# A change to a kernel

A Trainium2 kernel in raw Bass. Each change is traced through the code before it is run; then its result is given, and at the end why.

## The inputs

From the reference program:

~~~python
D_MODEL = 1024
BATCH = 1
SEQ = 256
DEPTH = 2
DEC_BATCH = 8
DEC_SEQ = 8
PAST_LEN = 1024
PAGE_SIZE = 128
BRANCH_W = 512
N_BRANCH = 4
A_HEADS = 4
A_DK = 128
A_DV = 128
B_HEADS = 8
B_Q_RANK = 384
B_KV_RANK = 256
B_NOPE = 64
B_ROPE = 32
B_VDIM = 64
C_CH = 512
C_WIDTH = 31
D_HEADS = 4
D_DK = 128
D_DV = 128
FFN_HIDDEN = -(-8 * D_MODEL // (3 * 256)) * 256
CHUNK = 128
Q_BLOCK = 128
ROPE_BASE = 10000.0
LN_EPS = 1e-5
RMS_EPS = 1e-6
DEEPNORM_ALPHA = (2 * DEPTH) ** 0.25
DEEPNORM_BETA = (8 * DEPTH) ** -0.25
CACHE_W = B_KV_RANK + B_ROPE
IN_SIZES = (A_HEADS * A_DK, A_HEADS * A_DK, A_HEADS * A_DV, A_HEADS * A_DV, A_HEADS, A_HEADS,
            B_Q_RANK, B_KV_RANK, B_ROPE,
            2 * C_CH,
            D_HEADS * D_DK, D_HEADS * D_DK, D_HEADS * D_DV, D_HEADS * D_DV,
            N_BRANCH * D_MODEL)
IN_OFFSETS = tuple(int(o) for o in np.cumsum(IN_SIZES)[:-1])
N_IN = int(sum(IN_SIZES))
A_F_OFFSET = IN_OFFSETS[4]
~~~

The reference program's inputs, by name, type and shape:

~~~text
x_prompt: float32 [1, 256, 1024]
x_sample: float32 [8, 8, 1024]
cache_mla: float32 [2, 80, 128, 288]
state_mlstm_C: float32 [2, 8, 4, 128, 128]
state_mlstm_n: float32 [2, 8, 4, 128]
state_mlstm_m: float32 [2, 8, 4]
state_conv: float32 [2, 8, 30, 512]
state_ret: float32 [2, 8, 4, 128, 128]
page_table: int32 [8, 8]
c_prompt: float32 [1, 1024]
c_sample: float32 [8, 1024]
w_ada: float32 [2, 1024, 6144]
b_ada: float32 [2, 6144]
w_in: float32 [2, 1024, 9896]
b_in: float32 [2, 9896]
mla_q_norm: float32 [2, 384]
mla_w_uq: float32 [2, 384, 768]
mla_kv_norm: float32 [2, 256]
mla_w_uk: float32 [2, 256, 8, 64]
mla_w_uv: float32 [2, 256, 8, 64]
conv_w: float32 [2, 31, 512]
conv_b: float32 [2, 512]
conv_ln_g: float32 [2, 512]
conv_ln_b: float32 [2, 512]
w_branch: float32 [2, 4, 512, 1024]
w_out: float32 [2, 1024, 1024]
ln1_g: float32 [2, 1024]
ln1_b: float32 [2, 1024]
w_ffn1: float32 [2, 1024, 2816]
w_ffn3: float32 [2, 1024, 2816]
w_ffn2: float32 [2, 2816, 1024]
ln2_g: float32 [2, 1024]
ln2_b: float32 [2, 1024]
~~~

## The kernel

This version passes the check below. Parts that the changes do not touch are left out, as marked.

~~~python
from contextlib import ExitStack
import numpy as np
import concourse.bass as bass
from concourse import mybir
from concourse.alu_op_type import AluOpType as ALU
F32 = mybir.dt.float32
F32R = mybir.dt.float32r
I32 = mybir.dt.int32
ACT = mybir.ActivationFunctionType
AX = mybir.AxisListType.X
P = 128
D_MODEL, SEQ, DEPTH, NB, TS, PAST, PAGE = 1024, 256, 2, 8, 8, 1024, 128
NS = NB * TS
T = SEQ + NS
KC = D_MODEL // P
H = 4
BH, NOPE, ROPE, VD = 8, 64, 32, 64
QR, KVR = 384, 256
# ... lines 19 to 24 left out
LN_EPS, RMS_EPS = 1e-5, 1e-6
QSCALE = P ** -0.5
BSCALE = (NOPE + ROPE) ** -0.5
# ... lines 28 to 37 left out
for _n, _w in (("aq", 512), ("ak", 512), ("av", 512), ("ao", 512), ("ai", 4), ("af", 4), ("bq", QR), ("bkv", KVR),
               ("bkr", ROPE), ("ca", CCH), ("cg", CCH), ("dq", 512), ("dk", 512), ("dv", 512), ("dg", 512),
               ("gates", 4 * D_MODEL)):
# ... lines 41 to 51 stand in the diff
    for _h in (0, 4):
        BLOCKS += [("in", f"g{_n}_{_h}", f"g{_n}_{_h + 1}"), ("in", f"g{_n}_{_h + 2}", f"g{_n}_{_h + 3}"), ("branch", _n, _h)]
# ... lines 54 to 61 left out
BLOCKS += [("in", "g1_6", "g1_7")]
BLOCKS += [("branch", 1, 0), ("branch", 1, 4)]
FFN = [("ffn", j) for j in range(FT)] + [("ffn2", i) for i in range(11)]
BLOCKS += [("out", i) for i in range(4)] + FFN[:1] + [("ada", 20)] + FFN[1:2] + [("ada", 23)] + FFN[2:] + STAGED
# ... lines 66 to 76 stand in the diff
        if _more and _b[0] == "ffn2" and _b[1] - 1 in ADA_BEHIND:
            ORDER.append((_l + 1, ("ada", ADA_BEHIND[_b[1] - 1])))
    if _more:
        ORDER += [(_l + 1, ("ada", 8)), (_l + 1, ("in", "small", "kv0")), (_l + 1, ("ada", 9))]
# ... lines 81 to 86 left out
SM = {}
# ... lines 88 to 91 left out
NSM = _at
# ... lines 93 to 101 left out
def constants():
# ... lines 103 to 153 left out
    c["eps"] = np.tile(np.array([[LN_EPS, RMS_EPS, 1.0, 0.0]], f), (P, 1))
# ... lines 155 to 163 left out
class Counts:
    def __init__(self, nc, ctx, known):
        self.nc, self.ctx, self.known = nc, ctx, known
        self.sems, self.value, self.total = {}, {}, {}
        self.waited, self.last = {}, {}
        self.layer = 0
# ... lines 170 to 173 left out
    def ev(self, name, label, by=1, layer=None):
        key = name, self.layer if layer is None else layer, label
        self.total[name] = self.total.get(name, 0) + by
        assert key not in self.value, key
        self.value[key] = self.total[name]
        self.last[name.split("_")[0]] = (name, self.total[name])
        return self.sem(name), by
    def at(self, name, label, layer=None):
        return self.sem(name), self.known[name, self.layer if layer is None else layer, label] if self.known else 1
    def times(self, name, each, layer=None):
        return self.sem(name), each * ((self.layer if layer is None else layer) + 1)
def decoder_program(nc, a, known):
    ctx = ExitStack()
    with ctx:
# ... lines 188 to 193 left out
        C = Counts(nc, ctx, known)
        ev, at, times = C.ev, C.at, C.times
# ... lines 196 to 201 left out
        def cs(name):
            o, n = CAT[name]
            return const[:, o:o + n]
        ident, gather = cs("ident"), cs("gather")
        ones = cs("causal")[:, P:2 * P]
        smallw = sb("smallw", [P, NSM])
# ... lines 208 to 229 left out
        stats = sb("stats", [P, 128])
# ... lines 231 to 253 left out
        grow = part(6 * T, dict(r=6, t=T), "r t", start=hh0)[0:4]
# ... lines 255 to 297 left out
        banks = {}
# ... lines 299 to 302 left out
        def landed(eng, block, layer=None):
# ... lines 304 to 313 left out
        with nc.Block() as block:
            block_end = {}
            @block.tensor
            def _(pe):
                zi, mi, turned = [0], [0], [0] * DEPTH
                zfree, mfree = [None] * 3, [None] * 4
                def bank(kind, name, freed_by, layer=None):
                    layer = C.layer if layer is None else layer
                    i, frees, tiles = (zi, zfree, zps) if kind == "z" else (mi, mfree, mps)
                    n = i[0] % len(tiles)
                    i[0] += 1
                    if frees[n]:
                        pe.wait_ge(*at(*frees[n]))
                    frees[n] = (*freed_by, layer)
                    banks[layer, name] = tiles[n]
                    return tiles[n]
                def weights(want, layer=None):
                    g = landed(pe, want, layer)
                    return g, ring[:, g % RING, :]
                def last_use(g, sem, name, layer=None):
                    block_end[g] = (sem, name, C.layer if layer is None else layer)
                for C.layer in range(DEPTH):
# ... lines 336 to 421 left out
                    def in_tiles(names, free, first=False, fill=(None, None)):
                        q = SPLIT.index(("in",) + names)
                        n, _ = weights(("in",) + names)
                        if first and C.layer:
                            opening_pair(q, n, names, free)
                            last_use(n, "pe_z", names[1])
                            return
                        for j, name in enumerate(names):
                            if first and j == 0:
                                opening_tile(q, n, name, free[j])
                            else:
                                split_tile(q, n, j, name, free[j], uhi, ulo)
                            if j == 1:
                                last_use(n, "pe_z", name)
                            if fill[j]:
                                fill[j]()
                    def turn(p, layer=None):
# ... lines 439 to 445 stand in the diff
                    def condition(i, layer, ks=range(KC)):
                        if ("ada", i) in STAGED:
                            pe.wait_ge(*times("in_staged", 16 * len(STAGED), layer))
                            n, w = None, staged["ada", i]
                        else:
                            n, w = weights(("ada", i), layer)
                        ps = banks[layer, ("ada", i)] if ks.start else bank("m" if layer and i < 8 or i >= 22 else "z", ("ada", i), ("act_mod", i), layer)
                        for k in ks:
                            g = 32 * (k % 4)
                            last = nc.tensor.matmul(ps[g:g + 32, 0:256], siluc[:, k, :], w[:, k * 256:(k + 1) * 256], start=k < 4, stop=k >= 4)
                        if ks.stop < KC:
                            return
                        last.then_inc(*ev("pe_z", ("ada", i), layer=layer))
                        if n is not None:
                            last_use(n, "pe_z", ("ada", i), layer)
                    def ada(a0, a1, through=True, layer=None):
                        layer = C.layer if layer is None else layer
                        for i in range(a0, a1):
                            condition(i, layer)
                            if i % 2 == 0 and turned[layer] < i:
                                turn(i // 2 - 1, layer)
                        if through:
                            turn(a1 // 2 - 1, layer)
# ... lines 469 to 481 left out
                    group("m", "kr_swap", ("dve_b", "kr t2"), [(cs("swapB")[64:96, 64:96], krz[64:96, :])], lambda ps: ps[64:96, 0:T])
                    pe.wait_ge(*at("act_b", ("sq", 1)))
                    group("m", "rms_kv", ("act_b", "std kv"), [(ones, sq5[:, k, :]) for k in range(2)])
                    def rms_bq():
# ... lines 486 to 495 stand in the diff
                    last_use(n, "pe_z", ("uq", 5))
                    pe.wait_ge(*at("dve_b", ("ckv", 1)))
                    ps = bank("m", "ckvT", ("act_q", "ckvtok"))
# ... lines 499 to 508 left out
                    pe.wait_ge(*times("in_wuv", 16))
# ... lines 510 to 521 left out
                    def prompt_scores(h):
                        if h == 0:
                            pe.wait_ge(*at("dve_q", "qpes"))
                            pe.wait_ge(*at("pool_k", "kpe all"))
                            pe.wait_ge(*at("dve_q", ("kodd", 3)))
                        for i in range(2):
                            group("m", ("ps", h, i), ("dve_pa", ("s", h, i)), [(q96[0:96, h, i * P:(i + 1) * P], k96[0:96, h, 0:(i + 1) * P])],
                                  lambda ps: ps[:, 0:(i + 1) * P])
                    def prompt_values(h):
                        for i in range(2):
                            pe.wait_ge(*at("dve_pa", ("norm", h, i)))
                            ps = bank("m", ("ppT", h, i), ("act_pa", ("ppT", h, i)))
                            for k in range(i + 1):
                                last = nc.tensor.transpose(ps[:, k * P:(k + 1) * P], pp[:, i, k * P:(k + 1) * P], ident)
                            last.then_inc(*ev("pe_m", ("ppT", h, i)))
                    def prompt_out(h):
                        if h == 0:
                            pe.wait_ge(*at("act_q", ("vlat", 1)))
                        o = 64 * (h % 2)
                        ps = bank("m", ("po", h), ("act_pa", ("yb", h)))
                        pe.wait_ge(*at("act_pa", ("ppT", h, 1)))
                        s = ppT[:, h % 2, :]
                        nc.tensor.matmul(ps[o:o + 64, 0:SEQ], vlat[:, 0, h * VD:(h + 1) * VD], s[:, 0:SEQ], start=True, stop=False)
                        nc.tensor.matmul(ps[o:o + 64, P:SEQ], vlat[:, 1, h * VD:(h + 1) * VD], s[:, SEQ:SEQ + P], start=False,
# ... lines 546 to 565 stand in the diff
                            if t == 0:
                                pe.wait_ge(*at("dve_dk" if X == "d" and s == "k" else f"act_{X}", (X + s, 3)))
                            ps = bank("m", (X, s + "T", t), (f"act_{X}t" if s == "k" else f"dve_{X}t", (s, t)))
# ... lines 569 to 571 left out
                    def scores(X, h):
                        if h == 0:
                            pe.wait_ge(*at("dve_a" if X == "a" else "dve_dk", (X + "q", 3)))
# ... lines 575 to 781 left out
                        def go():
                            if b >= 1:
                                sample_back(b - 1)
                            if b < NB:
                                sample_turn(b)
                            if b == CONV_NORM:
                                channel_sum("conv var", sqc, 4, ("act_cy", ("sq", 3)), ("act_cy", "std"))
                        return go
                    def at_the_end(b):
                        def go():
                            if b < NB:
                                sample_values(b)
                            else:
                                sample_out()
# ... lines 796 to 812 left out
                        return nc.tensor.matmul(banks[C.layer, ("strips", which)][g:g + 32, 0:T], ones[:, 0:32], u[:, k, :], start=k < 4, stop=k >= 4)
# ... lines 814 to 906 left out
                    def early_sums(j):
# ... lines 908 to 915 left out
                        elif j == 11:
                            pe.wait_ge(*at("act_n", ("strips", 2)))
                            group("m", ("mean", 2), ("dve_r", ("mu", 2, KC - 2)), [(gather, std[:])])
                    def last_sums():
# ... lines 920 to 933 stand in the diff
                            i = d * FT + j
# ... lines 935 to 954 left out
            def _(sp):
# ... lines 956 to 995 left out
                for g, (C.layer, b_) in enumerate(ORDER):
# ... lines 997 to 1012 left out
                    if b_ == ("ffn", 1):
                        sp.wait_ge(*times("out_rows", 32))
                        sp.wait_ge(*times("out_m", 16))
                        sp.wait_ge(*times("out_conv", 32))
                        sp.wait_ge(*times("out_state_ap", 16))
                        sp.wait_ge(*times("out_state_a", 16))
                        sp.wait_ge(*times("out_state_dp", 16))
                        sp.wait_ge(*times("out_state_d", 16))
                    if b_ == ("ffn", 15) and C.layer + 1 < DEPTH:
                        sp.wait_ge(*at("dve_r", ("x", 1, KC - 1)))
                        load_small(C.layer + 1)
# ... lines 1024 to 1030 stand in the diff
                        sp.wait_ge(*at("dve_b", "kpe"))
                        sp.dma_start(of(dram("o_rows_c"), "p c t"), ckv[:]).then_inc(C.sem("out_rows"), 16)
                        sp.dma_start(of(dram("o_rows_k"), "p t"), kpe[64:96, :]).then_inc(C.sem("out_rows"), 16)
                    if BLOCKS[n] == ("in", "cg3", "ca3"):
                        sp.wait_ge(*at("pe_m", ("po", BH - 1)))
                        sp.dma_start(ucs[:, :, :, 0:CW - 1], of(dram("hist"), "p j b t")).then_inc(C.sem("in_hist"), 16)
                    if BLOCKS[n] == ("in", "dq2", "dq3"):
                        sp.wait_ge(*at("act_ac", 1))
                        sp.dma_start(of(dram("o_cn_p"), "p h d"), cnp).then_inc(C.sem("out_state_ap"), 16)
                        sp.wait_ge(*at("dve_g", "mout"))
# ... lines 1041 to 1077 left out
            def _(act):
                for C.layer in range(DEPTH):
                    def go(sem, label, out, in_, func, **kw):
                        in_turn(act, "act")
                        return nc.scalar.activation(out, in_, func, **kw).then_inc(*ev(sem, label))
# ... lines 1083 to 1088 left out
                    def ada(a0, a1, layer=None):
                        layer = C.layer if layer is None else layer
                        for i in range(a0, a1):
                            act.wait_ge(*at("pe_z", ("ada", i), layer))
                            if i >= 2:
                                act.wait_ge(*at("pe_m", ("adaT", i // 2 - 1), layer))
                            elif layer:
                                act.wait_ge(*at("pe_m", ("adaT", 11), layer - 1))
                            in_turn(act, "act")
                            nc.scalar.activation(rowb[:, i % 2, :], banks[layer, ("ada", i)][:, 0:256], ACT.Copy).then_inc(*ev("act_mod", i, layer=layer))
# ... lines 1099 to 1114 left out
                    def after(name, *halves):
                        high(1 + [q for q, b in enumerate(SPLIT) if name in b[1:]][0], halves)
# ... lines 1117 to 1123 left out
                    if C.layer == 0:
                        for first in (0, KC // 2):
                            for n, i in enumerate(ADA_FIRST):
                                if n // 4 == first // 4:
# ... lines 1128 to 1131 left out
                                    nc.scalar.activation(rowb[:, i % 2, :], banks[0, ("ada", i)][:, 0:256], ACT.Copy).then_inc(*ev("act_mod", i))
# ... lines 1133 to 1143 left out
                    else:
                        act.wait_ge(*at("dve_u", "sc"))
                        for k in range(KC):
                            act.wait_ge(*at("dve_r", ("xn", 2, k), C.layer - 1))
                            prompt_high(k)
                            if k % (KC // 2) == KC // 2 - 1:
# ... lines 1150 to 1155 stand in the diff
                    act.wait_ge(pre["pre_const"], 16)
                    after("small", 0)
                    after("kv0", 1)
                    for i, name in enumerate(("kv0", "kv1", "bq0", "bq1", "bq2")):
                        if i >= 1:
                            after(name, (i + 1) % 2)
                        ps = z(name)
                        go("act_b", ("z", i), ckv[:, i, :] if i < 2 else bqz[:, i - 2, :], ps[:, 0:T], ACT.Identity, bias=sw(name))
# ... lines 1164 to 1173 stand in the diff
                        go("act_q", ("qr", r), qr[:, r, :], z(("uq", 4 + r))[:, 0:T], ACT.Copy)
                    go("act_q", "ckvtok", ckvtok[0:NS, :], m("ckvT")[0:NS, 0:KVR], ACT.Copy)
                    for j in range(4):
                        go("act_q", ("keven", j), k96[0:64, 2 * j, :], z(("kn", j))[0:64, 0:SEQ], ACT.Copy)
# ... lines 1178 to 1187 stand in the diff
                            go("act_pa", ("e", h, i), pp[:, i, 0:(i + 1) * P], pp[:, i, 0:(i + 1) * P], ACT.Exp,
                               bias=stats[:, 4 + i:5 + i], scale=BSCALE, accum_out=stats[:, 8 + i:9 + i])
                    def prompt_turned(h):
                        if h >= 2:
                            act.wait_ge(*at("pe_m", ("po", h - 2)))
                        go("act_pa", ("ppT", h, 0), ppT[:, h % 2, 0:P], m(("ppT", h, 0))[:, 0:P], ACT.Copy)
                        go("act_pa", ("ppT", h, 1), ppT[:, h % 2, P:3 * P], m(("ppT", h, 1))[:, 0:2 * P], ACT.Copy)
                    def prompt_y(h):
                        o = 64 * (h % 2)
# ... lines 1197 to 1228 stand in the diff
                        go("act_g", ("exp", t), col4[0:tn, t, 32:100], ps[0:tn, 32:100], ACT.Exp)
                    go("act_g", "wint", wint[:].rearrange("p h t -> p (h t)"), m("wint")[:, 0:H * NS], ACT.Exp)
# ... lines 1231 to 1242 left out
                    def head_norm(X, t):
                        tn = TOK[t][1]
                        act.wait_ge(*at(f"dve_{X}h", ("offset", t)))
                        for h in (2, 3):
                            go(f"act_{X}h", ("n", t, h), hh[0:tn, t, h, :], hh[0:tn, t, h, :], ACT.Identity,
                               bias=stats[0:tn, 32 + 8 * t + 2 * h:33 + 8 * t + 2 * h], scale=stats[0:tn, 64 + 4 * t + h:65 + 4 * t + h])
# ... lines 1249 to 1253 left out
                    def pair_keys(X, p):
                        if p == 0:
                            act.wait_ge(*at(f"pool_{X}k", 2))
                        if p >= 2:
                            act.wait_ge(*at("pe_m", (X, "cs", p - 2 + NB // 2, 1)))
                        elif X == "d":
                            act.wait_ge(*at("pe_m", ("a", "cs", NB - 2 + p, 1)))
                        go(f"act_{X}m", p, kmb[0:NS, p % 2, :], ktok[0:NS, 2].rearrange("p h d -> p (h d)"), ACT.Identity,
                           scale=cs("pairs")[0:NS, p:p + 1])
# ... lines 1263 to 1273 stand in the diff
                    after("dk0", 0)
                    decay(3)
                    after("dk1", 1)
# ... lines 1277 to 1305 left out
                    def gates(n, half, count=4, follow=True):
                        for i in range(half, half + count):
                            if follow:
                                after(f"g{n}_{i}", i % 2)
                            if n == GATE_ORDER[3]:
                                dst = acc[:, i, :]
                            else:
                                k = gate_seq.index((n, i))
                                dst = gt[:, k % 4, :]
                                if k >= 4:
                                    act.wait_ge(*at("dve_br", gate_seq[k - 4]))
                                elif k == 0:
                                    act.wait_ge(*times("out_conv", 32))
                            go("act_gt", (n, i), dst, z(f"g{n}_{i}")[:, 0:T], ACT.Sigmoid, bias=sw(f"g{n}_{i}"))
# ... lines 1320 to 1333 left out
                    gates(3, 1, 1)
# ... lines 1335 to 1341 stand in the diff
                            act.wait_ge(*at("dve_c", ("mu", j)))
# ... lines 1343 to 1345 left out
                    def conv_silu():
                        for j in range(4):
                            act.wait_ge(*at("dve_c", ("xn", j)))
                            go("act_cy", j, y[:, 2, j, :], y[:, 2, j, :], ACT.Silu, bias=sw("clb", j), scale=sw("clg", j))
                    def sample_exp(b):
# ... lines 1351 to 1356 left out
                        go("act_s", ("e", b, 1), pb[0:NS, r, 512:576], pb[0:NS, r, 512:576], ACT.Exp,
                           bias=stats[0:NS, 100 + r:101 + r], scale=BSCALE, accum_out=stats[0:NS, 105 + 2 * r:106 + 2 * r])
# ... lines 1359 to 1454 left out
                    def normed_high(k):
                        act.wait_ge(*at("dve_r", ("xn", 1, k)))
                        nc.scalar.activation(xhi[:, k, 0:SEQ], x[:, k, 0:SEQ], ACT.Identity, bias=mod[:, 24 + k, 0:1],
                                             scale=mod[:, 32 + k, 0:1]).then_inc(*ev("act_x", k))
# ... lines 1459 to 1472 left out
                    for k in range(KC // 2, KC):
                        nc.scalar.activation(acc[:, k, 0:SEQ], x[:, k, 0:SEQ], ACT.Identity, bias=mod[:, 24 + k, 0:1],
                                             scale=mod[:, 32 + k, 0:1]).then_inc(*ev("act_x", ("value", k)))
# ... lines 1476 to 1502 left out
                    go("act_n", ("sq", 2, KC - 1), acc[:, KC - 1, :], u[:, KC - 1, :], ACT.Square)
# ... lines 1504 to 1515 stand in the diff
                            act.wait_ge(*at("dve_r", ("xn", 2, k)))
                            nc.scalar.activation(x[:, k, :], u[:, k, :], ACT.Identity, bias=sw("ln2b", k)).then_inc(*ev("act_n", ("x", 2, k)))
            @block.vector
            def _(dve):
                for C.layer in range(DEPTH):
                    def V():
                        in_turn(dve, "dve")
                        return nc.vector
# ... lines 1524 to 1531 left out
                    def ada(a0, a1, layer=None):
                        layer = C.layer if layer is None else layer
                        dve.wait_ge(*times("in_small", 16, layer))
# ... lines 1535 to 1543 stand in the diff
                            return v[:, :, 1:9].rearrange("p k (b t) -> p k b t", t=1).to_broadcast([P, KC // 2, NB, TS])
                        samples = taps_ps[:, :].rearrange("p (k t) -> p k t", k=KC)
                        for first in (0, KC // 2):
# ... lines 1547 to 1551 left out
                            dve.wait_ge(*at("dve_mod", 2 * p + 5))
# ... lines 1553 to 1608 left out
                    V().tensor_scalar_add(grow[:, 5, :], ps[32:36, 0:T], sw("small")[32:36]).then_inc(*ev("dve_s", "f"))
                    V().tensor_scalar_add(krz[64:96, :], ps[64:96, 0:T], sw("small")[64:96]).then_inc(*ev("dve_s", "kr"))
                    dve.wait_ge(*at("dve_s", "f"))
                    V().scalar_tensor_tensor(out=grow[:, 1, :], in0=grow[:, 5, :], scalar=-1.0, in1=grow[:, 5, :], op0=ALU.mult, op1=ALU.max).then_inc(*ev("dve_g", "abs"))
                    dve.wait_ge(*at("dve_s", "kr"))
                    V().tensor_tensor(kpe[64:96, :], krz[64:96, :], cs("cosB")[64:96, :], ALU.mult).then_inc(*ev("dve_b", "kr t1"))
                    V().tensor_tensor(krz[64:96, :], m("kr_swap")[64:96, 0:T], cs("sinB")[64:96, :], ALU.mult).then_inc(*ev("dve_b", "kr t2"))
# ... lines 1616 to 1624 left out
                    V().reciprocal(tmp[:, 1, :], tmp[:, 0, :]).then_inc(*ev("dve_b", "r bq"))
                    dve.wait_ge(*at("dve_b", "r bq"))
                    for c in range(3):
                        V().scalar_tensor_tensor(out=bqz[:, c, :], in0=bqz[:, c, :], scalar=sw("qn", c), in1=tmp[:, 1, :], op0=ALU.mult,
                                               op1=ALU.mult).then_inc(*ev("dve_b", ("bq", c)))
                    for j in range(4):
                        ps = z(("uq", j))
                        dve.wait_ge(*at("act_q", ("even", j)))
                        V().tensor_copy(q96[0:64, 2 * j + 1, :], ps[64:128, 0:T]).then_inc(*ev("dve_q", ("odd", j)))
                    for j in range(4):
# ... lines 1635 to 1637 left out
                    for r in range(2):
                        dve.wait_ge(*at("act_q", ("qr", r)))
                        ps = m(("qr_swap", r))
                        V().tensor_tensor(tmp[:, 1, :], ps[:, 0:T], cs("sinB"), ALU.mult).then_inc(*ev("dve_q", ("t2", r)))
                        V().tensor_tensor(tmp[:, 0, :], qr[:, r, :], cs("cosB"), ALU.mult).then_inc(*ev("dve_q", ("t1", r)))
# ... lines 1643 to 1646 left out
                    for c in range(2):
                        ps = z(("qa", c))
                        V().tensor_copy(qabs[:, c, :, :].rearrange("p b (h t) -> p h b t", h=BH),
                                      ps[:, :].rearrange("p (h b t) -> p h b t", h=BH, b=NB)).then_inc(*ev("dve_q", ("qabs", c)))
# ... lines 1651 to 1656 left out
                        V().scalar_tensor_tensor(out=lf, in0=g7, scalar=0.0, in1=grow[:, 3, :], op0=ALU.min, op1=ALU.subtract).then_inc(*ev("dve_g", "lf"))
# ... lines 1658 to 1661 left out
                        V().tensor_copy(grow[:, 3, :], lf).then_inc(*ev("dve_g", "lf copy"))
                        V().tensor_copy(grow[:, 4, :], grow[:, 0, :]).then_inc(*ev("dve_g", "i copy"))
                        dve.wait_ge(*at("dve_g", "i copy"))
                        first = grow[:, 3, SEQ:T:TS]
                        V().tensor_tensor(mout[:, 1:9], first, m0[:], ALU.add).then_inc(*ev("dve_g", "lf m0"))
                        dve.wait_ge(*at("dve_g", "lf m0"))
                        V().tensor_tensor(grow[:, 4, SEQ:T:TS], mout[:, 1:9], grow[:, 0, SEQ:T:TS], ALU.max).then_inc(*ev("dve_g", "i first"))
                        V().memset(first, NEG).then_inc(*ev("dve_g", "lf first"))
                        dve.wait_ge(*at("dve_g", "lf first"))
                        V().tensor_tensor_scan(g7, grow[:, 3, :], grow[:, 4, :], 0.0, ALU.add, ALU.max).then_inc(*ev("dve_g", "m"))
                        dve.wait_ge(*at("dve_g", "m"))
                    def decay_rows():
                        V().tensor_copy(mout[:, 0:1], grow[:, 5, SEQ - 1:SEQ]).then_inc(*ev("dve_g", "mout p"))
                        V().tensor_copy(mout[:, 1:9], grow[:, 5, SEQ + TS - 1:T:TS]).then_inc(*ev("dve_g", "mout"))
                        V().tensor_tensor(growk[:, 0:T], grow[:, 2, :], g7, ALU.subtract).then_inc(*ev("dve_g", "b-m"))
# ... lines 1677 to 1679 left out
                    def input_rows():
                        dve.wait_ge(*at("pool_z", "r4"))
                        V().tensor_tensor(grow[:, 3, :], grow[:, 0, :], grow[:, 2, :], ALU.subtract).then_inc(*ev("dve_g", "i-b"))
                        dve.wait_ge(*at("dve_g", "i-b"))
                        V().tensor_copy(r4[0:4, :], grow[:, 3, :]).then_inc(*ev("dve_g", "r4 a"))
                        V().tensor_scalar_mul(r4[64:68, :], g7, -1.0).then_inc(*ev("dve_g", "r4 b"))
                        V().tensor_scalar_add(r4[96:100, 0:SEQ], grow[:, 3, 0:SEQ], growk[:, SEQ - 1:SEQ]).then_inc(*ev("dve_g", "r4 c"))
                        V().tensor_tensor(r4[96:100, SAMP].rearrange("p (b t) -> p b t", b=NB), grow[:, 3, SAMP].rearrange("p (b t) -> p b t", b=NB),
                                        growk[:, SEQ + TS - 1:T:TS].rearrange("p (b t) -> p b t", t=1).to_broadcast([4, NB, TS]),
                                        ALU.add).then_inc(*ev("dve_g", "r4"))
                    def prompt_max(h):
                        for i in range(2):
# ... lines 1692 to 1696 left out
                            V().tensor_tensor(pp[:, i, 0:n], m(("ps", h, i))[:, 0:n], cs("negP")[:, 256 - n:256], ALU.add).then_inc(*ev("dve_pa", ("s", h, i)))
                            dve.wait_ge(*at("dve_pa", ("s", h, i)))
                            V().reduce_max(stats[:, i:i + 1], pp[:, i, 0:n], AX).then_inc(*ev("dve_pa", ("max", h, i)))
                            dve.wait_ge(*at("dve_pa", ("max", h, i)))
                            V().tensor_scalar_mul(stats[:, 4 + i:5 + i], stats[:, i:i + 1], -BSCALE).then_inc(*ev("dve_pa", ("nm", h, i)))
                    def prompt_norm(h):
                        for i in range(2):
                            dve.wait_ge(*at("act_pa", ("e", h, i)))
                            V().reciprocal(stats[:, 12 + i:13 + i], stats[:, 8 + i:9 + i]).then_inc(*ev("dve_pa", ("r", h, i)))
                            dve.wait_ge(*at("dve_pa", ("r", h, i)))
                            V().tensor_scalar_mul(pp[:, i, 0:(i + 1) * P], pp[:, i, 0:(i + 1) * P], stats[:, 12 + i:13 + i]).then_inc(*ev("dve_pa", ("norm", h, i)))
                    for i in range(BH):
                        xx, j = A_STREAM[i] if i < len(A_STREAM) else ("", 0)
                        if xx == "aq":
                            for h in (j, j + 1):
                                V().tensor_scalar(qm[:, h, :], z(f"aq{h}")[:, 0:T], sw(f"aq{h}"), QSCALE, ALU.add, ALU.mult).then_inc(*ev("dve_a", ("aq", h)))
# ... lines 1713 to 1718 left out
                            decay_rows()
                        elif i == 4:
                            input_rows()
                        prompt_norm(i)
                        if i in (2, 4, 6):
                            ada(6 + i, 8 + i)
                    def tokens(X, t):
                        tn = TOK[t][1]
                        V().tensor_copy(vtok[0:tn, t, :, 0:P], m((X, "vT", t))[0:tn, :].rearrange("p (h d) -> p h d", h=H)).then_inc(*ev(f"dve_{X}t", ("v", t)))
                    def conv_in(j):
                        if j == 0:
                            dve.wait_ge(*at("pe_m", ("po", BH - 1)))
# ... lines 1731 to 1736 left out
                    def decay(h):
                        ps = m(("rb", h))
                        if h >= 2:
                            dve.wait_ge(*at("dve_aw", ("w2", h - 2)))
                        for i, (o, n, src, t, rows_) in enumerate(((0, 256, 0, 0, P), (256, 128, P, 1, P), (384, NS, SEQ, 2, NS))):
                            if i == 0:
                                dve.wait_ge(*at("act_g", ("exp", 2)))
# ... lines 1744 to 1763 left out
                        V().tensor_tensor(wb[0:NS, h % 2, 384:448], ps[0:NS, 384:448], ds, ALU.mult).then_inc(*ev(f"dve_{X}w", ("w2", h)))
# ... lines 1765 to 1859 left out
                    def rotate(x_, h):
# ... lines 1861 to 1863 left out
                        ps, bias = z(f"{x_}{h}"), sw(f"{x_}{h}")
# ... lines 1865 to 2036 left out
                        V().tensor_scalar_mul(u[:, d, :], x[:, d, :], ALPHA).then_inc(*ev("dve_r", "ax"))
# ... lines 2038 to 2052 left out
                        nc.vector.tensor_tensor(u[:, d, SAMP], ps[:, SAMP], u[:, d, SAMP], ALU.add).then_inc(*ev("dve_r", ("mu", 2, d)))
# ... lines 2054 to 2068 left out
                            nc.vector.tensor_scalar_mul(x[:, half, :], x[:, half, :], ALPHA).then_inc(*ev("dve_r", ("ax", half.start)))
# ... lines 2070 to 2079 left out
                            nc.vector.tensor_tensor(u[:, d, SAMP], ps[:, SAMP], x[:, d, SAMP], ALU.add).then_inc(*ev("dve_r", ("r", 1, d)))
# ... lines 2081 to 2091 left out
                            nc.vector.tensor_scalar_mul(ps[:, 0:SEQ], ps[:, 0:SEQ], mod[:, g + d, 0:1]).then_inc(*ev("dve_r", ("gp", which, d)))
# ... lines 2093 to 2155 left out
                        V().tensor_tensor(ps[:, 0:T], ps[:, 0:T], std[:], ALU.mult).then_inc(*ev("dve_r", ("fr", name)))
                        nc.vector.tensor_copy(own, ps[:, T:T + 9]).then_inc(*ev("dve_r", ("fb", name)))
# ... lines 2158 to 2162 left out
                            nc.vector.tensor_tensor(x[:, k, :], u[:, k, :], rstd, ALU.mult).then_inc(*ev("dve_r", ("xn", 1, k)))
# ... lines 2164 to 2219 left out
                        nc.vector.tensor_tensor(normed2[:, k, :], u[:, k, :], rstd, ALU.mult).then_inc(*ev("dve_r", ("xn", 2, k), layer=layer))
# ... lines 2221 to 2228 left out
            def _(pool):
                for C.layer in range(DEPTH):
# ... lines 2231 to 2311 left out
                    def conv_taps(first, last):
                        for k in range(first, last):
# ... lines 2314 to 2319 left out
                            if k == 0:
                                bias = smallw[:, SM["cb"]:SM["cb"] + 4].rearrange("p (j b k) -> p j b k", b=1, k=1).to_broadcast([P, 4, NB, TS])
# ... lines 2322 to 2381 left out
def pack(inp):
# ... lines 2383 to 2396 left out
    for l in range(L):
        w_in, b_in = g["w_in"][l], g["b_in"][l]
        uq = g["mla_w_uq"][l].reshape(QR, BH, NOPE + ROPE)
        uq = tiles(np.concatenate([uq[:, :, :NOPE].reshape(QR, -1), uq[:, :, NOPE:].reshape(QR, -1)], 1)).reshape(P, -1)
        uk = g["mla_w_uk"][l]
# ... lines 2402 to 2444 left out
    turned = np.zeros(latT.shape[:3] + (P,), latT.dtype)
# ... lines 2446 to 2481 left out
~~~

## The check

Each version is built for the chip and then run in the instruction-level simulator with its race detector on. The run must end, and the outputs must be finite and agree with the reference within bounds. A version can fail by a data race, a semaphore race, a deadlock, NaN or inf, wrong values, a read of memory that it has not written, or a refusal by the build. The simulator fills memory that was never written with NaN and refuses most reads of bytes that still belong to an earlier tile.

## Change 1, to the kernel above

~~~diff
--- before.py
+++ after.py
@@ -41,11 +41,11 @@
     OFF[_n] = _at
     _at += _w
 GATE_ORDER = (0, 3, 2, 1)
-A_STREAM = [("ak", 0), ("ak", 2), ("aq", 0), ("aq", 2), ("av", 0), ("av", 2), ("ao", 2)]
+A_STREAM = [("ao", 2), ("ak", 0), ("ak", 2), ("aq", 0), ("aq", 2), ("av", 0), ("av", 2)]
 ADA_FIRST = (0, 1, 4, 5, 2, 3, 6, 7)
 BLOCKS = ([("ada", a) for a in ADA_FIRST] + [("in", "small", "kv0"), ("in", "kv1", "bq0"), ("in", "bq1", "bq2")]
-          + [("in", "ao0", "ao1"), ("uq",), ("uk",), ("ukT",)]
-          + [b for k, (x, i) in enumerate(A_STREAM) for b in (("in", f"{x}{i}", f"{x}{i + 1}"), ("ada", 8 + k))]
+          + [("in", "ao0", "ao1"), ("ada", 8), ("uq",), ("uk",), ("ukT",)]
+          + [b for k, (x, i) in enumerate(A_STREAM) for b in [("in", f"{x}{i}", f"{x}{i + 1}")] + [("ada", 8 + k)] * (k > 0)]
           + [("in", "cg0", "ca0"), ("ada", 15)] + [("in", f"cg{j}", f"ca{j}") for j in range(1, 4)]
           + [("in", f"{x}{i}", f"{x}{i + 1}") for x in ("dk", "dq", "dv", "dg") for i in (0, 2)])
 for _n in GATE_ORDER[:2]:
@@ -66,11 +66,16 @@
 NBLK = len(BLOCKS)
 SPLIT = [b for b in BLOCKS if b[0] in ("in", "out")]
 RING = 3
+PROMPT_ADA = [{k: 8 + k for k in range(7)}, {0: 10, 1: 11, 3: 12, 4: 13, 6: 14}]
 ADA_BEHIND = {2 + a: a for a in range(8)}
 ORDER = []
 for _l in range(DEPTH):
     _more = _l < DEPTH - 1
-    for _b in BLOCKS[8:] if _l else BLOCKS:
+    _blocks = BLOCKS[8:] if _l else BLOCKS
+    if _l:
+        _prompt = {("ada", 8 + _k): [("ada", PROMPT_ADA[_l][_k])] if _k in PROMPT_ADA[_l] else [] for _k in range(7)}
+        _blocks = [_c for _b in _blocks for _c in _prompt.get(_b, [_b])]
+    for _b in _blocks:
         if (_l, _b) in ORDER or _b in STAGED:
             continue
         ORDER.append((_l, _b))
@@ -439,7 +444,7 @@
                         layer = C.layer if layer is None else layer
                         turned[layer] = 2 * p + 2
                         pe.wait_ge(*at("act_mod", 2 * p + 1, layer))
-                        ps = bank("m", ("adaT", p), ("dve_mod", ("sum", p)), layer)
+                        ps = bank("m", ("adaT", p), ("dve_mod", 2 * p + 1), layer)
                         for j in range(4):
                             last = nc.tensor.transpose(ps[:, j * P:(j + 1) * P], rowb[:, j // 2, j % 2 * P:(j % 2 + 1) * P], ident)
                         last.then_inc(*ev("pe_m", ("adaT", p), layer=layer))
@@ -486,10 +491,13 @@
                         pe.wait_ge(*at("act_b", ("sq", 4)))
                         group("m", "rms_bq", ("act_b", "std bq"), [(ones, sq5[:, k, :]) for k in range(2, 5)])
                     in_tiles(("ao0", "ao1"), [("act_a", ("ao", 0)), ("act_a", ("ao", 1))], fill=(rms_bq, None))
+                    fill = PROMPT_ADA[C.layer]
+                    ada(fill[0], fill[0] + 1, through=False)
                     n, w = weights(("uq",))
-                    n2, w2 = weights(("uk",))
                     pe.wait_ge(*at("dve_b", ("bq", 2)))
                     for j in range(6):
+                        if j == 5:
+                            n2, w2 = weights(("uk",))
                         src = [(w[:, (3 * j + k) * P:(3 * j + k + 1) * P] if 3 * j + k < 16 else
                                 w2[:, 1024 + (3 * j + k - 16) * P:1024 + (3 * j + k - 15) * P], bqz[:, k, :]) for k in range(3)]
                         group("z", ("uq", j), ("dve_q", ("odd", j)) if j < 4 else ("act_q", ("qr", j - 4)), src)
@@ -546,20 +554,24 @@
                                          stop=True).then_inc(*ev("pe_m", ("po", h)))
                     def conv_tiles(j, *fill):
                         in_tiles((f"cg{j}", f"ca{j}"), [("act_c", ("sg", j)), ("dve_c", ("glu2", j))], fill=fill)
-                    for i in range(BH):
-                        if i < len(A_STREAM):
-                            xx, j = A_STREAM[i]
-                            fr = "dve_a" if xx == "aq" else "act_a"
-                            in_tiles((f"{xx}{j}", f"{xx}{j + 1}"), [(fr, (xx, j)), (fr, (xx, j + 1))])
+                    for i, (xx, j) in enumerate(A_STREAM):
+                        fr = "dve_a" if xx == "aq" else "act_a"
+                        in_tiles((f"{xx}{j}", f"{xx}{j + 1}"), [(fr, (xx, j)), (fr, (xx, j + 1))])
                         prompt_scores(i)
                         if i >= 1:
                             prompt_values(i - 1)
+                        if i and i in fill:
+                            ada(fill[i], fill[i] + 1, through=False)
                         if i >= 2:
                             prompt_out(i - 2)
-                        if (2 if C.layer else 0) <= i < len(A_STREAM):
-                            ada(8 + i, 9 + i, through=False)
-                    conv_tiles(0, lambda: prompt_out(BH - 2), lambda: prompt_values(BH - 1))
+                    def last_scores():
+                        prompt_scores(BH - 1)
+                        prompt_values(BH - 2)
+                    conv_tiles(0, last_scores, None)
                     ada(15, 16, through=False)
+                    prompt_out(BH - 3)
+                    prompt_out(BH - 2)
+                    prompt_values(BH - 1)
                     def to_tokens(X, t):
                         t0, tn = TOK[t]
                         for s, src in (("k", km), ("v", vm)):
@@ -920,14 +932,17 @@
                         pe.wait_ge(*at("act_n", ("sqs", 2)))
                         ps = bank("m", ("var", 2), ("dve_r", ("xn", 2, KC - 1)))
                         nc.tensor.matmul(ps[:, 0:T], gather, std[:], start=True, stop=False)
-                        if C.layer + 1 < DEPTH:
-                            ada(8, 9, through=False, layer=C.layer + 1)
+                        more = C.layer + 1 < DEPTH
                         pe.wait_ge(*at("dve_r", ("mu", 2, KC - 1)))
                         group("m", ("rest", 2), ("dve_r", ("mu all", 2)), [(ones, u[:, KC - 1, :])])
                         pe.wait_ge(*at("act_n", ("sq", 2, KC - 1)))
                         nc.tensor.matmul(ps[:, 0:T], ones, acc[:, KC - 1, :], start=False, stop=True).then_inc(*ev("pe_m", ("var", 2)))
-                        if C.layer + 1 < DEPTH:
-                            ada(9, 10, through=False, layer=C.layer + 1)
+                        if more:
+                            ada(8, 9, through=False, layer=C.layer + 1)
+                            pe.wait_ge(*at("dve_r", ("rs", 2)))
+                            condition(9, C.layer + 1, range(KC // 2))
+                            pe.wait_ge(*at("dve_r", ("xn", 2, KC // 2 - 1)))
+                            condition(9, C.layer + 1, range(KC // 2, KC))
                     for d in range(KC):
                         ps = bank("z", ("fo", d), ("dve_r", ("r" if d < KC - 1 else "mu", 2, d)))
                         for j in range(FT):
@@ -1024,7 +1039,7 @@
                     if n == 3:
                         sp.dma_start(m0[:], of(dram("m0"), "h b")).then_inc(C.sem("in_m0"), 16)
                         sp.dma_start(wuv[:], of(dram("wuv"), "p c f")).then_inc(C.sem("in_wuv"), 16)
-                    if BLOCKS[n] == ("in", "ak0", "ak1"):
+                    if BLOCKS[n] == ("in", "cg1", "ca1"):
                         sp.dma_start(state[:], of(dram("stateA"), "p b h d")).then_inc(C.sem("in_state_a"), 16)
                     if BLOCKS[n] == ("in", "aq0", "aq1"):
                         sp.wait_ge(*at("dve_b", ("ckv", 1)))
@@ -1150,6 +1165,7 @@
                                 first = k - KC // 2 + 1
                                 act.wait_ge(*at("dve_u", ("s2", first)))
                                 go("act_uh", ("samples", first), uhi[:, first:k + 1, SAMP], samples[:, first:k + 1, :], ACT.Copy)
+                        ada(9, 10)
                         for k in range(KC):
                             nc.scalar.activation(x1[:, k, :], normed2[:, k, :], ACT.Identity, bias=sw("ln2b", k), scale=sw("ln2g", k)
                                                  ).then_inc(*ev("act_n", ("x", 2, k), layer=C.layer - 1))
@@ -1164,10 +1180,12 @@
                         go("act_b", ("sq", i), sq5[:, i, :], ps[:, 0:T], ACT.Square, bias=sw(name))
                     go("act_b", "std kv", std[:], m("rms_kv")[:, 0:T], ACT.Sqrt, bias=cs("eps")[:, 1:2], scale=1.0 / KVR)
                     go("act_b", "std bq", tmp[:, 0, :], m("rms_bq")[:, 0:T], ACT.Sqrt, bias=cs("eps")[:, 1:2], scale=1.0 / QR)
+                    if C.layer:
+                        act.wait_ge(*times("out_y", 32, C.layer - 1))
                     for h in (0, 1):
-                        if C.layer and h == 0:
-                            act.wait_ge(*times("out_y", 32, C.layer - 1))
                         go("act_a", ("ao", h), y[:, 0, h, :], z(f"ao{h}")[:, 0:T], ACT.Sigmoid, bias=sw(f"ao{h}"))
+                    fill = PROMPT_ADA[C.layer]
+                    ada(fill[0], fill[0] + 1)
                     for j in range(4):
                         go("act_q", ("even", j), q96[0:64, 2 * j, :], z(("uq", j))[0:64, 0:T], ACT.Copy)
                     for r in range(2):
@@ -1178,10 +1196,11 @@
                     for t in range(2):
                         go("act_q", ("vlat", t), vlat[:, t, :], z(("vt", t))[:, :], ACT.Copy)
                     after("ao0", 0, 1)
-                    act.wait_ge(*at("dve_g", "abs"))
-                    go("act_g", "e", grow[:, 2, :], grow[:, 1, :], ACT.Exp, scale=-1.0)
-                    act.wait_ge(*at("act_g", "e"))
-                    go("act_g", "ln", grow[:, 3, :], grow[:, 2, :], ACT.Ln, bias=cs("eps")[0:4, 2:3])
+                    def forget_logs():
+                        act.wait_ge(*at("dve_g", "abs"))
+                        go("act_g", "e", grow[:, 2, :], grow[:, 1, :], ACT.Exp, scale=-1.0)
+                        act.wait_ge(*at("act_g", "e"))
+                        go("act_g", "ln", grow[:, 3, :], grow[:, 2, :], ACT.Ln, bias=cs("eps")[0:4, 2:3])
                     def prompt_exp(h):
                         for i in range(2):
                             act.wait_ge(*at("dve_pa", ("nm", h, i)))
@@ -1197,32 +1216,38 @@
                         go("act_pa", ("yb", h), y[o:o + 64, 1, h // 2, 0:SEQ], m(("po", h))[o:o + 64, 0:SEQ], ACT.Copy)
                     act.wait_ge(*at("pe_z", ("uq", 5)))
                     act.wait_ge(*at("dve_q", ("t1", 1)))
-                    for i in range(BH):
-                        xx, j = A_STREAM[i] if i < len(A_STREAM) else ("", 0)
-                        for h in (j, j + 1) if xx else ():
+                    for i in range(len(A_STREAM)):
+                        xx, j = A_STREAM[i]
+                        for h in (j, j + 1):
                             after(f"{xx}{h}", h % 2)
                             if xx == "ak" or xx == "av":
                                 dst = (km if xx == "ak" else vm)[:, h, :]
                                 go("act_a", (xx, h), dst, z(f"{xx}{h}")[:, 0:T], ACT.Identity, bias=sw(f"{xx}{h}"))
                             elif xx == "ao":
                                 go("act_a", (xx, h), y[:, 0, h, :], z(f"{xx}{h}")[:, 0:T], ACT.Sigmoid, bias=sw(f"{xx}{h}"))
+                        if i == 0:
+                            forget_logs()
+                        else:
+                            prompt_turned(i - 1)
                         prompt_exp(i)
-                        if i >= 1:
-                            prompt_turned(i - 1)
+                        if i and i in fill:
+                            ada(fill[i], fill[i] + 1)
                         if i >= 2:
                             prompt_y(i - 2)
-                        if (2 if C.layer else 0) <= i < len(A_STREAM):
-                            ada(8 + i, 9 + i)
                     def conv_sigmoid(j):
-                        after(f"cg{j}", 0)
                         go("act_c", ("sg", j), gt[:, j, :], z(f"cg{j}")[:, 0:T], ACT.Sigmoid, bias=sw(f"cg{j}"))
+                    after("cg0", 0)
+                    prompt_turned(BH - 2)
+                    prompt_exp(BH - 1)
                     conv_sigmoid(0)
+                    after("ca0", 1)
+                    ada(15, 16)
+                    prompt_y(BH - 3)
                     prompt_y(BH - 2)
-                    after("ca0", 1)
                     prompt_turned(BH - 1)
-                    ada(15, 16)
+                    prompt_y(BH - 1)
+                    after("cg1", 0)
                     conv_sigmoid(1)
-                    prompt_y(BH - 1)
                     for t, (t0, tn) in enumerate(TOK):
                         ps = m(("g4T", t))
                         go("act_g", ("col", t), col4[0:tn, t, 0:32], ps[0:tn, 0:32], ACT.Copy)
@@ -1263,11 +1288,13 @@
                     after("ca1", 1)
                     tokens("a", 0)
                     tokens("a", 1)
+                    after("cg2", 0)
                     conv_sigmoid(2)
                     tokens("a", 2)
                     decay(0)
                     after("ca2", 1)
                     decay(1)
+                    after("cg3", 0)
                     conv_sigmoid(3)
                     decay(2)
                     after("ca3", 1)
@@ -1335,7 +1362,11 @@
                     head_norm("d", 1)
                     head_norm("d", 2)
                     gates(3, 2, 2)
-                    gates(3, 4)
+                    gates(3, 4, 2)
+                    gates(3, 6, 2, follow=False)
+                    go("act_s", "early", stats[:, 31:32], ones[:, 0:1], ACT.Exp)
+                    after("g3_6", 0)
+                    after("g3_7", 1)
                     def conv_squares():
                         act.wait_ge(*times("out_conv", 32))
                         for j in range(4):
@@ -1504,12 +1535,10 @@
                     ps = m(("rest", 2))
                     go("act_n", "rest", gt[:, 0, :], ps[:, 0:T], ACT.Copy, scale=-1.0 / D_MODEL)
                     go("act_n", "rest squared", gt[:, 1, :], ps[:, 0:T], ACT.Square, scale=1.0 / D_MODEL)
-                    if C.layer + 1 < DEPTH:
-                        ada(8, 9, C.layer + 1)
                     act.wait_ge(*at("dve_r", ("var", 2)))
                     go("act_n", ("std", 2), std[:], tmp[:, 1, :], ACT.Sqrt, bias=cs("eps")[:, 0:1])
                     if C.layer + 1 < DEPTH:
-                        ada(9, 10, C.layer + 1)
+                        ada(8, 9, C.layer + 1)
                     if C.layer == DEPTH - 1:
                         act.wait_ge(*times("in_ln2", 16))
                         for k in range(KC):
@@ -1535,9 +1564,10 @@
                         for p in range(a0 // 2, a1 // 2):
                             to = mod[:, 4 * p:4 * p + 4, :]
                             dve.wait_ge(*at("pe_m", ("adaT", p), layer))
-                            strips = banks[layer, ("adaT", p)][:, :].rearrange("p (j g c) -> p j c g", j=4, g=4)[:, :, 0:9, :]
-                            V().reduce_sum(to, strips, AX).then_inc(*ev("dve_mod", ("sum", p), layer=layer))
-                            V().tensor_tensor(to, to, smallw[:, 4 * p:4 * p + 4].rearrange("p (j c) -> p j c", c=1).to_broadcast([P, 4, 9]),
+                            turned = banks[layer, ("adaT", p)][:, :].rearrange("p (j g c) -> p j g c", j=4, g=4)
+                            total = turned[:, :, 0, 16:25]
+                            V().reduce_sum(total, turned[:, :, :, 0:9].rearrange("p j g c -> p j c g"), AX).then_inc(*ev("dve_mod", ("sum", p), layer=layer))
+                            V().tensor_tensor(to, total, smallw[:, 4 * p:4 * p + 4].rearrange("p (j c) -> p j c", c=1).to_broadcast([P, 4, 9]),
                                             ALU.add).then_inc(*ev("dve_mod", 2 * p + 1, layer=layer))
                     def modulate_halves():
                         def per_batch(v):
~~~

### Trace

1. Hunks in order.
- Tables: `A_STREAM` starts with `("ao", 2)`. `("ada", 8)` moves behind `ao0`, and blocks `ada` 9 to 14 stand behind k = 1..6.
- `PROMPT_ADA` and `_prompt` give layer 1 its own places for `ada` 10 to 14 in `ORDER`.
- PE `turn`: the "m" bank is freed by `("dve_mod", 2 * p + 1)`, not `("sum", p)`.
- PE: `ada(fill[0], ...)` after `ao0`; the `uk` weights are taken at j == 5.
- PE prompt loop: seven trips, with `ada` before `prompt_out`; the last scores sit inside `conv_tiles(0)`.
- PE layer end: `condition(9)` for the next layer is split in two halves.
- SP: the `state` load moves to block `cg1`.
- ACT: `ada(9, 10)` goes into the layer-1 opening; the prompt loop, `forget_logs`, the `after` calls and the end-of-layer `ada` are reordered. One early Exp writes `stats[:, 31:32]`.
- DVE `ada`: the strip sum goes to PSUM, columns 16:25 of group 0, and is then added into `mod`.

2. `ORDER` against PE use, layer 0. The blocks run ao0, ada8, uq, uk, ukT, ao2, ak0, ada9, ak2, ada10, aq0, ada11, aq2, ada12, av0, ada13, av2, ada14, cg0, ada15. PE takes `fill[0] = 8` after ao0, then 9 at i=1 through 14 at i=6, then 15. These match.

3. Layer 1. `(1, ("ada", 8))` and `(1, ("ada", 9))` are appended at the end of layer 0. Then 8→10 (k=0), 9→11 (k=1), 10→none, 11→12 (k=3), 12→13 (k=4), 13→none, 14→14 (k=6). PE uses 10 after ao0, 11 at i=1, 12 at i=3, 13 at i=4 and 14 at i=6. The weight order matches here too.

4. `uk` at j == 5: `w2` is read only where `3 * j + k >= 16`. The first such index is 3·5+1 = 16, so j = 0..4 never touch it. The name is bound in time.

5. DVE `ada`: does the sum overwrite a strip that it still reads? The bank is viewed as 4 × 4 × 32 columns. The reads cover c 0:9 of every g, and the writes go to g = 0, c 16:25, so they are disjoint. The output is fp32 in PSUM, which the Trainium skill's PSUM page allows for VectorE. The following add has one PSUM input (`total`) and one SBUF input (`smallw`), so the limit of one PSUM tensor input is kept. The bank must now live until the add, and `turn` names that event.

6. That event is worth following, because the release of the `adaT` bank hangs on where DVE runs `ada`. The DVE prompt loop is not in the diff: `prompt_norm(i)`, then `if i in (2, 4, 6): ada(6 + i, 8 + i)`. So p=4 (`dve_mod` 9) comes at i=2, p=5 (`dve_mod` 11) at i=4 and p=6 at i=6, in both layers.

7. Layer 0 on PE. The opening turns pairs up to p=3. `ada(10, 11)` at i=2 calls `turn(4)`. The m sequence is ps20, ps21, ppT10, ppT11, adaT4, po0, ps30, ps31, ppT20. The last is four places after adaT4 and waits for `dve_mod` 9. DVE reaches that right after `prompt_norm(2)`, and ppT20 needs `("norm", 2, 0)` anyway. This does not block. adaT5 at i=4 and adaT6 at i=6 have the same form.

8. Layer 1 on PE. At the end of layer 0, `turned[1]` is 8 through `turn(3)`, and `condition(9, ...)` calls no turn. In layer 1, `ada(fill[0], fill[0] + 1, through=False)` is `ada(10, 11)`. Then `i % 2 == 0 and turned[layer] < i` is 8 < 10, so `turn(4)` runs there, before `uq`. It waits for `act_mod` 9, which the new ACT `ada(9, 10)` in the opening supplies. It then takes an m bank whose release is `("dve_mod", 9)` of layer 1.

9. Which allocation meets that bank again? `mps` has four tiles, as `mfree = [None] * 4` shows. After adaT4 come the two `("qr_swap", r)` groups (DVE reads them through `m(...)`) and `bank("m", "ckvT", ...)`. The fourth is then `group("m", ("ps", 0, 0), ...)`, unless left-out lines allocate further m banks; those would only bring the meeting earlier. At the meeting, `pe.wait_ge(*at(*frees[n]))` waits for `dve_mod` 9 of layer 1.

10. Can DVE give `dve_mod` 9 without that allocation? It is emitted only by `ada(8, 10)` at i=2, since `assert key not in self.value` forbids a second emission. Before that call DVE must pass `prompt_norm(0)`, `prompt_norm(1)` and `prompt_norm(2)`, each waiting on `("e", h, i)` from ACT. ACT's `prompt_exp(h)` waits for `("nm", h, i)`, which comes from `prompt_max(h)`, and `prompt_max` reads `m(("ps", h, i))`. So `dve_mod` 9 needs the scores of heads 0 to 2, while PE holds `("ps", 0, 0)`, or an earlier m bank, until `dve_mod` 9.

11. Could some escape exist? The semaphore value for label 9 is fixed by its place in DVE's emission order, so earlier increments do not reach it. PE's instruction stream is in program order for its waits, so no later PE work passes the blocked wait. Left-out opening lines could have run `turn(4)` for layer 1 already, setting `turned` to 10, but that bank would then be taken even earlier with the same release, so the cycle stays. The old form avoided it: `(2 if C.layer else 0) <= i` put `ada(10)` at i=2, the trip on which DVE consumes it.

12. The next pair shows the same mismatch. Layer 1 runs `ada(12, 13)` at i=3, so adaT5 is allocated there. Then come po1, ps40, ps41 and ppT30, the fourth, which waits for `dve_mod` 11. DVE emits that at i=4 after `prompt_norm(4)`. `prompt_max(4)` overwrites `pp`, which the ppT30 transpose must first have read; its exact wait is left out. This is a second, later obstruction.

13. Remaining places, briefly. The `state` load at `cg1` comes later than before; its readers and any aliasing are left out. In ACT, `prompt_turned(i - 1)` before `prompt_exp(i)` needs ppT of head i-1, which PE issues after scores i, so this closes. In the tail, `last_scores` runs after tile `cg0`; ACT waits for `cg0`, then `prompt_turned(BH - 2)`, then `prompt_exp(BH - 1)`, which agrees with PE. The early Exp writes column 31 of `stats`; the printed uses around it are 12:14 and 32 upward. The split `condition(9)` accumulates k=0..7 with `start=k < 4` and signals only at the end, as intended.

14. Weighing. Layer 0 traces through on the printed lines. In layer 1, PE waits for a DVE event that lies behind scores PE has not issued, and this holds on every schedule. The forecast is a deadlock between PE and DVE (with ACT) over the `adaT` bank of pair 4, early in the prompt attention of layer 1.

Verdict before the run: it deadlocks (chance of passing: 5 in 100).

### Result

The version deadlocked.

~~~text
DeadlockException: Deadlock detected!
simulate(): machine quiescent with 13 timeline(s) still parked — deadlock:
  Core 0: PE waits for DVE, DVE waits for PE.
  Core 0: PE is stuck at I-6302 (Matmult, kernel.py:345): dve_mod (Sem122) is 32 and must be >= 34. DVE I-20437 (TensorReduce, kernel.py:1569) would add 1, but comes 75 instructions after I-20317, where DVE is stuck; 15 more instructions would add to it.
  Core 0: DVE is stuck at I-20317 (EventSemaphore, just before kernel.py:1727): pe_m (Sem111) is 211 and must be >= 212. PE I-6302 (Matmult, kernel.py:345) would add 1, but PE is stuck at it; 188 more instructions would add to it.
  Core 0: SP is stuck at I-12732 (DMACopy, kernel.py:989): pe_z (Sem108) is 253 and must be >= 255. PE I-6332 (Matmult, kernel.py:425) would add 1, but comes 26 instructions after I-6302, where PE is stuck; 182 more instructions would add to it.
  Core 0: PL is stuck at I-23526 (EventSemaphore, just before kernel.py:2268): act_hq (Sem113) is 98 and must be >= 99. ACT I-15959 (Activation, kernel.py:1129) would add 1, but comes 7 instructions after I-15950, where ACT is stuck; 73 more instructions would add to it.
  Core 0: ACT is stuck at I-15950 (EventSemaphore, just before kernel.py:1097): dve_pa (Sem129) is 80 and must be >= 83. DVE I-20318 (TensorTensor, kernel.py:1727) would add 1, but comes 1 instruction after I-20317, where DVE is stuck; 79 more instructions would add to it.
~~~

## Trying a fix

Steps 8 to 10 found it: PE's `dve_mod` 34 is label 9 of layer 1, DVE's `pe_m` 212 is `("ps", 0, 0)`, and ACT's `dve_pa` 83 is its `("nm", 0, 0)`. DVE must consume pair 4 before the prompt loop and, by step 12, pair 5 at `i == 3`.

~~~diff
--- before.py
+++ after.py
@@ -1736,4 +1736,7 @@
                             dve.wait_ge(*at("dve_pa", ("r", h, i)))
                             V().tensor_scalar_mul(pp[:, i, 0:(i + 1) * P], pp[:, i, 0:(i + 1) * P], stats[:, 12 + i:13 + i]).then_inc(*ev("dve_pa", ("norm", h, i)))
+                    fill = PROMPT_ADA[C.layer]
+                    if fill[0] == 10:
+                        ada(8, 10)
                     for i in range(BH):
                         xx, j = A_STREAM[i] if i < len(A_STREAM) else ("", 0)
@@ -1751,6 +1754,6 @@
                             input_rows()
                         prompt_norm(i)
-                        if i in (2, 4, 6):
-                            ada(6 + i, 8 + i)
+                        if i and fill.get(i) in (10, 12, 14):
+                            ada(fill[i] - 2, fill[i])
                     def tokens(X, t):
                         tn = TOK[t][1]
~~~

DVE now follows `PROMPT_ADA`. Layer 0 keeps trips 2, 4 and 6; layer 1 takes pair 4 before `prompt_max(0)`, pair 5 after `prompt_norm(3)` and pair 6 at 6. PE issues each `adaT` before the work DVE then awaits, and `dve_mod` 11 precedes `ppT` of head 3. The earlier write of `mod[:, 16:20, :]` could meet a reader in left-out lines, and the layer-1 tail or the final values could hide another fault; layer 0 has run the same forms. Chance of passing: 80 in 100.

The patched version passed the check.

The run confirms that DVE's new places end the cycle and that no fault behind it fails the check; the patched version was not run on a chip. The patch cures the fault. Every part of the change stays, and the added wait of DVE puts no new order before `prompt_max(0)`, because `("ps", 0, 0)` already needs `dve_mod` 9. The pair 5 hunk was not run alone.

## Why change 1 failed

The code decides the rule: a bank's release must not lie behind work that needs the bank's next use. Before the change, the DVE line `if i in (2, 4, 6)` was safe because PE began layer 1's `ada(8 + i, ...)` at i=2. A chip would hang too, since the Trainium skill's page on debugging hangs lists unsatisfiable semaphore waits as a cause.

The trace in hindsight. The forecast was right. Steps 9 and 10 decided it, and the result confirms both: no left-out line brought the meeting forward.

Step 12 left its second obstruction partly on an unseen wait. Printed lines complete that cycle: ACT runs `prompt_turned(3)` before `prompt_exp(4)`, while `("ppT", 3, 0)` waits for `dve_mod` 11, which DVE gives after `prompt_norm(4)`. So step 13 is wrong that the order of `prompt_turned(i - 1)` before `prompt_exp(i)` closes without harm: at i=4 of layer 1 it is part of this cycle. No run shows this deadlock. The patched version lacks it, because `fill[3]` is 12 and DVE runs `ada(10, 12)` at i=3. Step 13's doubt on the `state` load rested on left-out lines; the patched version passes with that load unchanged.

To carry over. When a change moves a producer that takes a rotating PSUM bank on one engine, find the consumer that frees it on the other engine. Then count allocations to the bank's next use, in every layer, and check that the consumer does not need that use first.
